# A change to a kernel

A Trainium2 kernel in Tile. Each change is traced through the code before it is run; then its result is given, and at the end why.

## The inputs

From the reference program:

~~~python
D_MODEL = 1024
BATCH = 1
SEQ = 512
DEPTH = 1
DEC_BATCH = 8
DEC_SEQ = 4
PAST_LEN = 2048
PAGE_SIZE = 128
A_HEADS = 8
A_HD = 64
A_WIDTH = A_HEADS * A_HD
MOBA_BLOCK = 256
MOBA_TOPK = 3
MOBA_QCHUNK = 32
HG_HEADS = 4
HG_DK = 128
HG_DV = 128
HG_KWIDTH = HG_HEADS * HG_DK
HG_WIDTH = HG_HEADS * HG_DV
HG_CHUNK = 64
D_FF = 2816
CONV_W = 3
N_BRANCH = 2
IN_SIZES = [A_WIDTH, A_WIDTH, A_WIDTH, HG_KWIDTH, HG_KWIDTH, HG_WIDTH, HG_WIDTH, D_MODEL, D_MODEL]
IN_COLS = sum(IN_SIZES)
IN_SPLITS = [int(s) for s in np.cumsum(IN_SIZES)[:-1]]
EPS = 1e-6
kernel_name = "moba_hgrn2_gated_parallel_hybrid_step"
_drawn_inputs = setup_inputs
def setup_inputs(seed: int = 0) -> dict:
    key = jax.random.key(seed)
    ks = jax.random.split(key, 24)
    f32 = jnp.float32
    n_pages = PAST_LEN // PAGE_SIZE
    n_used = DEC_BATCH * n_pages
    n_phys = n_used + n_used // 4
    def nrm(k, shape, s):
        return jax.random.normal(k, shape, f32) * s
    return {
        "x_prompt": nrm(ks[0], (BATCH, SEQ, D_MODEL), 1.0),
        "x_sample": nrm(ks[1], (DEC_BATCH, DEC_SEQ, D_MODEL), 1.0),
        "cache_k": nrm(ks[2], (DEPTH, n_phys, PAGE_SIZE, A_HEADS, A_HD), 1.0),
        "cache_v": nrm(ks[3], (DEPTH, n_phys, PAGE_SIZE, A_HEADS, A_HD), 1.0),
        "state_hgrn": nrm(ks[4], (DEPTH, DEC_BATCH, HG_HEADS, HG_DK, HG_DV), 0.5),
        "state_conv": nrm(ks[5], (DEPTH, DEC_BATCH, CONV_W - 1, D_FF), 1.0),
        "page_table": jax.random.permutation(ks[6], n_phys)[:n_used].reshape(DEC_BATCH, n_pages).astype(jnp.int32),
        "c_prompt": nrm(ks[7], (BATCH, D_MODEL), 1.0),
        "c_sample": nrm(ks[8], (DEC_BATCH, D_MODEL), 1.0),
        "norm1_g": 1.0 + nrm(ks[9], (DEPTH, D_MODEL), 0.05),
        "norm2_g": 1.0 + nrm(ks[10], (DEPTH, D_MODEL), 0.05),
        "w_ada": nrm(ks[11], (DEPTH, D_MODEL, 6 * D_MODEL), 0.5 * D_MODEL ** -0.5),
        "b_ada": nrm(ks[12], (DEPTH, 6 * D_MODEL), 0.01),
        "w_in": nrm(ks[13], (DEPTH, D_MODEL, IN_COLS), D_MODEL ** -0.5),
        "hgrn_lb_logits": nrm(ks[14], (DEPTH + 1, HG_KWIDTH), 0.1),
        "hg_norm_g": 1.0 + nrm(ks[15], (DEPTH, HG_WIDTH), 0.05),
        "w_a_out": nrm(ks[16], (DEPTH, A_WIDTH, D_MODEL), A_WIDTH ** -0.5),
        "w_b_out": nrm(ks[17], (DEPTH, HG_WIDTH, D_MODEL), HG_WIDTH ** -0.5),
        "w_o": nrm(ks[18], (DEPTH, D_MODEL, D_MODEL), D_MODEL ** -0.5),
        "w_up": nrm(ks[19], (DEPTH, D_MODEL, 2 * D_FF), D_MODEL ** -0.5),
        "conv_w": nrm(ks[20], (DEPTH, CONV_W, D_FF), CONV_W ** -0.5),
        "conv_b": nrm(ks[21], (DEPTH, D_FF), 0.01),
        "w_down": nrm(ks[22], (DEPTH, D_FF, D_MODEL), D_FF ** -0.5),
        "final_g": 1.0 + nrm(ks[23], (D_MODEL,), 0.05),
    }
def setup_inputs(seed=0):
    import zlib
    import numpy as np
    out = dict(_drawn_inputs(seed))
    spreads = {}
    factors = {'cache_k': 5.451, 'cache_v': 5.19, 'b_ada': 2.696, 'hg_norm_g': 8.0, 'conv_b': 35.841}
    for name, (base, spread) in spreads.items():
        noise = np.random.default_rng([zlib.crc32(name.encode()), seed]).standard_normal(out[name].shape)
        drawn = base * np.exp(spread * noise) if base else spread * noise
        out[name] = __import__('jax').numpy.asarray(drawn.astype(out[name].dtype))
    for name, factor in factors.items():
        out[name] = (out[name] * factor).astype(out[name].dtype)
    return out
~~~

## The kernel

This version passes the check below. Parts that the changes do not touch are left out, as marked.

~~~python
from contextlib import ExitStack
import numpy as np
import concourse.bass as bass
import concourse.tile as tile
from concourse import mybir
from concourse._compat import with_exitstack
F32 = mybir.dt.float32
F32R = mybir.dt.float32r
U32 = mybir.dt.uint32
I32 = mybir.dt.int32
AF = mybir.ActivationFunctionType
OP = mybir.AluOpType
AX = mybir.AxisListType
PSUM = bass.MemoryType.PSUM
D = 1024
KT = 8
SEQ = 512
NB = 8
TS = 4
HALF = 272
TOK = 544
A_H = 8
HD = 64
G_H = 4
NPAGE = 16
FT = 22
EPS = 1e-6
NEG = -1e30
NU = 14
NG = 3
LOADS = "s c a0 x w0 a1 a2 w1 a3"
STEPS = "A00 A01 A02 A03 C0 F0 Q0 P00 P01 Q1 P10 P11 Q2 P20 P21 Q31 P30 S00 N0 P31 N1 E0 L0d0 S01 G0 S02 L0p2 L0d1 A10 A11 A12 K00 K01 K02 K10 A13 C1 K11 F1 K12 G1 A20 A21 A22 A23 C2 K20 K21 F2 K22 G2 K30 K31 K32 S10 S11 S12 L1d1 L1d2 A30 L1d0 A31 A32 A33 C3 F3 K40 K41 K42 G3 K50 K51 K52 K60 K61 K62 K70 K71 K72"
STARTS = ((0, 2), (2, 2), (4, 2), (6, 2))
NWO = 6
NU0 = 5
FIN = ((0, 0, 1), (1, 1, 1), (0, 2, 2), (1, 4, 1), (0, 5, 2), (0, 7, 1))
PM = (1, 4)
# ... lines 38 to 47 stand in the diff
LEVELS = (64, 32, 16, 8, 4, 2, 1)
BASE = (16, 8, 4, 2, 1, 0)
def _consts():
    p = np.arange(128)
    cols = {}
    cols["ident"] = np.eye(128)
    cols["o128"] = np.full((128, 128), 1.0 / 128)
    b4, h4, q4 = p // 32, (p // 4) % 8, p % 4
    cols["diag"] = (h4[:, None] == (np.arange(512) // 64)[None, :])
    e = np.arange(16)
    cols["sel"] = (b4[:, None] == (e // 4)[None]) & (q4[:, None] == (e % 4)[None])
    own = np.full((128, 2, 8, 4), NEG)
    for g in range(2):
        for r in range(128):
            own[r, g, 4 * g + b4[r], : q4[r] + 1] = 0.0
    cols["own"] = own.reshape(128, 64)
    s, t = (p % 32)[:, None], np.arange(32)[None, :]
    m = []
    for h in BASE:
        if h == 0:
            m.append(s == t)
        else:
            m.append((s // (2 * h) == t // (2 * h)) & (s % (2 * h) < h) & (t % (2 * h) >= h))
    cols["base"] = np.stack(m, 1).reshape(128, -1)
    cols["blk"] = np.repeat((p // 32)[:, None] == np.arange(4)[None], 32, 1)
    cols["causal"] = np.where(np.arange(128)[None] <= p[:, None], 0.0, NEG)
    n = np.arange(8)
    cols["lt"] = np.tile((n[None, :] < n[:, None]).reshape(1, 64), (128, 1))
# ... lines 76 to 80 left out
    off, at = {}, 0
    for k, v in cols.items():
        off[k] = (at, v.shape[1])
        at += v.shape[1]
    return np.ascontiguousarray(np.concatenate([np.asarray(v, np.float32) for v in cols.values()], 1)), off
_CONST, _OFF = _consts()
class Paced:
# ... lines 88 to 99 left out
    def matmul(self, out, lhsT, rhs, **kw):
        n = 1
        for d in rhs.shape[1:]:
            n *= d
        self._add(lhsT, n, 0.00044 if lhsT.dtype == F32R else 0.00167)
        return self.eng.matmul(out, lhsT, rhs, **kw)
    def transpose(self, out, in_, ident):
        self._add(in_, in_.shape[0], 0.00085)
        return self.eng.transpose(out, in_, ident)
class Side:
    def __init__(self, gen, due=0.0, tiled=False):
        self.gen, self.due, self.tiled = gen, due, tiled
@with_exitstack
def layer_kernel(ctx, tc, i, o):
# ... lines 114 to 119 left out
    ps = ctx.enter_context(tc.tile_pool(name="psum", bufs=1, space=PSUM))
    def bank(tag, bufs):
        return ps.tile([128, 512], F32, name=tag, tag=tag, bufs=bufs)
    def gbank():
        return bank("g", NG)
    def sbank():
        return bank("s", 5 - NG)
    def msbank():
        return bank("ms", 1)
    def abank():
        return bank("acc", 1)
    def mbank():
        return bank("macc", 1)
    con = pC.tile([128, _CONST.shape[1]], F32, name="con")
    NI = 128
    def C(name):
        a, n = _OFF[name]
        return con[:, a:a + n]
    ident = C("ident")
# ... lines 139 to 158 left out
        raw = pW.tile([128, 4, 128], F32, name="wraw", tag="wraw", bufs=WR)
        wq[0].dma_start(raw[:, :n], src)
        count[0] += 1
        p, bufs = (extra[0], 1) if extra and count[0] % (WS + 1) == 0 else (pW, WS)
        hi = p.tile([128, 4, 128], F32R, name="whi", tag="whi", bufs=bufs)
# ... lines 164 to 168 left out
    def gemm_chunk(w, m, k0, nk, xh, xl, evac, halves, pts, wt=None):
        n = min(4, nk - k0)
        hi, lo = wt or weights(i[w][m, :, k0:k0 + n], n)
        for f in halves:
            if k0 == 0 and f not in pts:
                pts[f] = gbank()
            pt = pts[f][:, :HALF]
            for k in range(n):
                mh, ml = xh(k0 + k, f), xl(k0 + k, f)
                first, last = k0 + k == 0, k0 + k == nk - 1
                pe.matmul(pt, hi[:, k, :], mh, start=first, stop=False)
# ... lines 180 to 182 left out
                evac(f, pt)
    def gemm(w, m, nk, xh, xl, evac, halves=(0, 1), wt=None):
        pts = {}
        for c in range(0, nk, 4):
            gemm_chunk(w, m, c, nk, xh, xl, evac, halves, pts, wt and [t[:, c:c + 4] for t in wt])
    def half(f):
        return slice(f * HALF, (f + 1) * HALF)
    def rows(t):
        return lambda k, f: t[:, k, half(f)]
    def halves_of(t):
        return lambda k, f: t[:, f, k]
    def units_of(t):
        return lambda k, f: t[k][:, half(f)]
    sides = []
    def side(gen, lat=0.0, tiled=False):
        sides.append(Side(gen, pe.t + lat, tiled))
    def later(lat, fn):
        def gen():
            fn()
            return
            yield
        side(gen(), lat)
    def run(sd):
        try:
            y = next(sd.gen)
        except StopIteration:
            sides.remove(sd)
            return
        lat, sd.tiled = y if isinstance(y, tuple) else (y, False)
        sd.due = pe.t + lat
    def serve():
        while True:
            due = sorted((sd for sd in sides if sd.due <= pe.t), key=lambda sd: sd.due)
            flat = [sd for sd in due if not sd.tiled]
            if flat:
                run(flat[0])
            elif due and (len(due) > 1 or pe.t - due[0].due > SLACK or pe.mode[1] < 128):
                run(due[0])
            else:
                return
    def weave(main):
        for _ in main:
            serve()
    def finish_sides(*gens):
        while any(sd.gen in gens for sd in sides):
            serve()
            if sides and all(sd.due > pe.t for sd in sides):
                pe.t = min(sd.due for sd in sides)
            elif sides:
                pe.t += 0.5
    def pieces(w, m, nk, xh, xl, evac):
        pts = {}
        for c in range(0, nk, 4):
            n = min(4, nk - c)
            wt = weights(i[w][m, :, c:c + n], n)
            for f in range(2):
                gemm_chunk(w, m, c, nk, xh, xl, evac, (f,), pts, wt)
                yield
    def proj(m, evac):
        return pieces("w_in", m, 8, rows(hh), rows(hl), evac)
    held = [0]
    def split(hi, lo, x):
        copy_act(hi, x)
        tt(lo, x, hi.bitcast(F32), OP.subtract)
# ... lines 247 to 255 left out
    pX = tc.alloc_tile_pool(name="gates", bufs=1, reuse_waits="tile")
    tga = pX.tile([128, 8, TOK], F32, name="tga")
# ... lines 258 to 278 left out
    def ada_load(u, kp):
        k0, n = STARTS[u]
        for s in range(2):
            c0 = 128 * k0 % 512
            sync.dma_start(wada[u][2 * kp + s], i["w_ada"][2 * s + k0 // 4, kp][:, :, c0:c0 + 128 * n])
    def ada_mm(u, pa, kp):
        n = STARTS[u][1]
        for kk in range(2):
            k = 2 * kp + kk
            for g in range(4):
                pe.matmul(pa[32 * g:32 * g + 32, :64 * n], cs[:, k, :],
                          wada[u][2 * kp + g // 2][:, kk, 64 * n * (g % 2):64 * n * (g % 2) + 64 * n],
                          start=k == 0, stop=k == 7, skip_group_check=True)
# ... lines 292 to 295 left out
    def ada_finish(u, sm):
        k0, n = STARTS[u]
        c = n // 2
        kr = slice(k0, k0 + n)
        pt = sbank()
        for y in range(c):
            pe.transpose(pt[:, 128 * y:128 * y + 128], sm[:, 128 * y:128 * y + 128], ident)
# ... lines 303 to 310 left out
    def norm_finish(u):
        k0, n = STARTS[u]
        kr = slice(k0, k0 + n)
# ... lines 314 to 321 left out
        scale(k0)
        scale(k0 + 1)
        for kk in range(n):
            k = k0 + kk
            dve.scalar_tensor_tensor(prompt(hl[:, k]), prompt(xt[:, k]), modT[:, 0, k, 0:1],
                                     prompt(hh[:, k]).bitcast(F32), op0=OP.add, op1=OP.subtract)
            if kk == 0:
                split(hh[:, kr, 256:288], hl[:, kr, 256:288], hs0[:, kr])
# ... lines 330 to 343 left out
    for t in LOADS.split():
# ... lines 345 to 347 left out
        elif t[0] == "w":
            raws[int(t[1])] = early_load(int(t[1]))
        elif t == "x":
            for k in range(0, 8, 2):
                sync.dma_start(xt[:, k:k + 2], i["x"][:, k:k + 2])
        elif t == "s":
            sync.dma_start(sv, i["sv"])
        elif t == "c":
# ... lines 356 to 367 left out
    stat = [msbank(), abank()]
    for t in STEPS.split():
# ... lines 370 to 376 left out
        elif t[0] == "P":
            f = int(t[2])
            pe.matmul(stat[f][:, :HALF], ones0, sq[u][:, 0, half(f)], start=u == 0, stop=u == 3)
        elif t[0] == "N":
            act.activation(rs0[:, half(u)], stat[u][:, :HALF], AF.Ln, bias=eps)
        elif t[0] == "E":
            act.activation(rs0, rs0, AF.Exp, scale=-0.5)
            pool.tensor_tensor(hs0, xt[:, :, 256:288], rs0[:, None, 256:288].to_broadcast([128, 8, 32]), op=OP.mult)
        elif t[0] == "A":
            if t[2] == "0":
                pas[u] = mbank()
            ada_mm(u, pas[u], int(t[2]))
        elif t[0] == "C":
            sms[u] = ada_copy(u, pas[u])
        elif t[0] == "F":
            ada_finish(u, sms[u])
        elif t[0] == "G":
            norm_finish(u)
        elif t[0] == "S":
            for m in map(int, t[2:]):
                if (u, m) not in wts:
                    for y in range(3):
                        wts[u, y] = [(pW if u else p0).tile([128, 4, 128], F32R, name=n_, tag=n_, bufs=WS if u else 3)
                                     for n_ in ("whi", "wlo")]
                copy_act(wts[u, m][0], raws[u][m])
        elif t[0] == "L":
            for m in map(int, t[3:]):
                {"p": pool, "d": dve}[t[2]].tensor_tensor(wts[u, m][1], raws[u][m], wts[u, m][0].bitcast(F32), op=OP.subtract)
        elif t[0] == "K":
            if not early:
                early = [(0, {0: gbank(), 1: gbank()}), (1, {0: gbank(), 1: abank()}), (2, {0: sbank(), 1: msbank()})]
# ... lines 408 to 410 left out
    pU = tc.alloc_tile_pool(name="units", bufs=1, side="right", reuse_waits="tile")
    def free(n):
        held[0] -= n
    def unit(name, dt=F32):
        held[0] += 1
        return pU.tile([128, TOK], dt, name=name, tag="u", bufs=NU)
# ... lines 417 to 420 left out
    pM = tc.alloc_tile_pool(name="moba", bufs=1, reuse_waits="tile")
    extra.append(pM)
    qbd = pM.tile([128, 4, NB, 32], F32, name="qbd")
    vs = pM.tile([128, 4, 32], F32, name="vs")
    ks = pM.tile([128, 4, 32], F32, name="ks")
    vst = pM.tile([32, 512], F32, name="vst")
    qT, kT, vtm, vts, halfway = {}, {}, {}, {}, {}
# ... lines 428 to 444 left out
    def k_evac(m):
        def f_(f, pt):
            t = part("kT", m, f, kT)
            copy_act(t[:, half(f)], pt)
            if f:
                sync.dma_start(o["kT"][:, m], kT[m])
                dve.tensor_copy(ks[:, m], kT[m][:, 256:288])
        return f_
    def v_evac(m):
        def f_(f, pt):
# ... lines 455 to 457 left out
            if f:
                sync.dma_start(o["vT"][:, m], vts[m])
                dve.tensor_copy(vs[:, m], vts[m][:, 256:288])
                later(LT, lambda: turn(m, vtm, "vtm"))
        return f_
    def turn(m, to, name):
        tb = gbank()
        for t in range(4):
            pe.transpose(tb[:, 128 * t:128 * t + 128], vts[m][:, col(t):col(t) + 128], ident)
        to[m] = unit(name)
        dve.tensor_copy(to[m][:, :512], tb)
# ... lines 469 to 472 left out
    order = tc.manual_schedule(engines={pe.engine})
    order.__enter__()
    for _ in proj(3, q_evac(3)):
        pass
    issued = {}
    def page_load(out, src, pat, n):
        key = (0, 1, 0, 1, 0)[sum(map(len, issued.values())) % 5]
        eng = pool if key else sync
        past = issued.setdefault(key, [])
        def go():
            return eng.value_load(page[0:1, n:n + 1], min_val=0, max_val=src.shape[0] - 1)
        if len(past) >= 8:
            with tc.issue_after(past[-8]):
                r = go()
        else:
            r = go()
        past.append(eng.dma_start(out, src[bass.ds(r, 1)].rearrange(pat)).ins)
    S = {}
    def pages(src, pat, g, j):
        ts = []
        for b_ in range(4):
            t = pM.tile([128, 2, 512], F32, name="pg", tag="pg", bufs=NPG)
            for e in range(2):
                page_load(t[:, e], i[src], pat, (4 * g + b_) * NPAGE + 2 * j + e)
            ts.append(t)
# ... lines 498 to 506 stand in the diff
            d["pt"] = msbank()
        pt = d["pt"][:, c0:c0 + 256]
        kt = pages("K", "o p h t -> (o p) (h t)", g, j)
        for hp in range(4):
            for b_ in (3, 2, 1, 0):
                pe.matmul(pt[32 * b_:32 * b_ + 32, :], qbd[:, hp, 4 * g + b_, :], kt[b_][:, :, 128 * hp:128 * hp + 128],
# ... lines 513 to 521 stand in the diff
                          ks[:, hp],
                          start=hp == 0, stop=hp == 3, skip_group_check=True)
        own = pM.tile([128, 32], F32, name="own", tag="own", bufs=1)
        tt(own, po[:, :32], C("own")[:, 32 * g:32 * g + 32], OP.add)
        bs, bm = d["bs"], d["bm"]
        lo_, hi_ = bs[:, None, :].to_broadcast([128, 8, 8]), bs[:, :, None].to_broadcast([128, 8, 8])
        c1 = pM.tile([128, 8, 8], F32, name="c1", tag="c1", bufs=1)
        c2 = pM.tile([128, 8, 8], F32, name="c2", tag="c2", bufs=1)
        tt(c1, lo_, hi_, OP.is_gt)
        tt(c2, lo_, hi_, OP.is_equal)
        tt(c2, c2, C("lt").rearrange("p (n m) -> p n m", n=8), OP.mult)
        tt(c1, c1, c2, OP.add)
        rk = pM.tile([128, 8], F32, name="rk", tag="rk", bufs=1)
        dve.tensor_reduce(rk, c1, axis=AX.X, op=OP.add)
        dve.tensor_scalar(rk, rk, 2.5, NEG, op0=OP.is_gt, op1=OP.mult)
        mx = pM.tile([128, 10], F32, name="mx", tag="mx", bufs=1)
        tt(mx[:, :8], bm, rk, OP.add)
        dve.tensor_reduce(mx[:, 8:9], own, axis=AX.X, op=OP.max)
        dve.tensor_reduce(mx[:, 9:10], mx[:, :9], axis=AX.X, op=OP.max)
        dve.tensor_scalar(rk, rk, mx[:, 9:10], 0.125, op0=OP.subtract, op1=OP.mult)
        dve.tensor_scalar(mx[:, 9:10], mx[:, 9:10], -0.125, None, op0=OP.mult)
        l9 = pM.tile([128, 10], F32, name="l9", tag="l9", bufs=2)
        for n in range(8):
            v = d["s"][:, 256 * n:256 * n + 256]
            act.activation(v, v, AF.Exp, bias=rk[:, n:n + 1], scale=0.125, accum_out=l9[:, n:n + 1])
        po_ = pM.tile([128, 32], F32, name="pown", tag="pown", bufs=1)
        act.activation(po_, own, AF.Exp, bias=mx[:, 9:10], scale=0.125, accum_out=l9[:, 8:9])
# ... lines 549 to 618 stand in the diff
            return pU.tile([128, TOK], F32R, name=tag + "r", tag=tag, bufs=bufs)[:, :512]
        qs, ks = [tile("EX", 2) for _ in range(2)], [tile("hs", 3) for _ in range(2)]
        kl = [tile("k2", 1), tile("hs", 3)]
        for h2, r in enumerate(rs):
            q, k = qT[m][r, :512], prompt(kT[m][r])
            copy_act(qs[h2][r], q)
            copy_act(ks[h2][r].rearrange("p (f c) -> p f c", f=2), k)
            copy_act(ks[h2][rs[1 - h2]].rearrange("p (f c) -> p f c", f=2), k)
            tt(qs[h2][rs[1 - h2]], q, qs[h2][r].bitcast(F32), OP.subtract)
            for r_ in rs:
                tt(kl[h2][r_].rearrange("p (f c) -> p f c", f=2), k,
                   ks[h2][r].bitcast(F32).rearrange("p (f c) -> p f c", f=2), OP.subtract)
        free(2)
        return qs, ks, kl
    def attend_scores(q, qs, ks, kl):
        nk = 128 * (q + 1)
        w = max(256, nk)
        pts = [sbank() for _ in range(2)]
        for h2 in range(2):
            c = slice(128 * q, 128 * q + 128)
            pe.matmul(pts[h2][:, :w], qs[h2][:, c], ks[h2][:, :w], start=True, stop=False)
            pe.matmul(pts[h2][:, :w], qs[h2][:, c], kl[h2][:, :w], start=False, stop=True)
        ps_ = []
        for h2 in range(2):
            pt = pts[h2]
            tt(pt[:, nk - 128:nk], pt[:, nk - 128:nk], C("causal"), OP.add)
# ... lines 645 to 653 left out
    def attend_transpose(q, ps_):
        nk = 128 * (q + 1)
        pTs = []
        for h2 in range(2):
            tb = sbank()
            for j in range(q + 1):
                pe.transpose(tb[:, 128 * j:128 * j + 128], ps_[h2][:, 128 * j:128 * j + 128], ident)
            pTs.append(own("eb", 2))
            copy_act(pTs[h2][:, :nk], tb[:, :nk])
        return pTs
    def attend_values(m, q, acc, pTs):
        for j in range(q + 1):
            for h2 in (1, 0):
                pe.matmul(acc[64 * h2:64 * h2 + 64, 128 * q:128 * q + 128], vtm[m][:, 128 * j + 64 * h2:128 * j + 64 * h2 + 64],
                          pTs[h2][:, 128 * j:128 * j + 128], start=j == 0, stop=j == q, skip_group_check=True)
        if q == 3:
            oa[m] = unit("oa")
            for f in range(2):
                dve.tensor_copy(oa[m][:, pcol(f)], acc[:, 256 * f:256 * f + 256])
            free(1)
    def attention():
        past, parts = None, {}
        for m in range(4):
            if m not in parts:
                while m not in qT or m not in kT:
# ... lines 679 to 685 left out
            acc = None
            for q in range(4):
# ... lines 688 to 690 left out
                if q == 3 and m + 1 in qT and m + 1 in kT:
                    parts[m + 1] = attend_split(m + 1)
                yield 3.0 + 0.8 * q
                acc = acc or abank()
                pTs = attend_transpose(q, ps_)
                while m not in vtm:
                    yield 1.0
                past = (m, q, acc, pTs)
# ... lines 699 to 701 left out
    F, K, Q, V, G2, ob = {}, {}, {}, {}, {}, {}
# ... lines 703 to 718 left out
    def hi_evac(m):
        def f_(f, pt):
# ... lines 721 to 724 left out
            if f:
                vi_done.append(m)
                later(LT, lambda: turn(m, V, "V"))
# ... lines 728 to 739 left out
    base = C("base").rearrange("p (l t) -> p l t", t=32).bitcast(U32)
# ... lines 741 to 749 left out
    eb, el, Ab, big, pb, ops, Aj, Sj = {}, {}, {}, {}, {}, {}, {}, {}
    def rec_decay(j):
# ... lines 752 to 758 left out
        dve.tensor_tensor_scan(F[j], C("reset"), F[j], 0.0, op0=OP.mult, op1=OP.add)
    def rec_ends(j):
# ... lines 761 to 767 left out
        Ab[j] = pC.tile([128, 4, 32], F32, name="Ab", tag="Ab", bufs=2)
# ... lines 769 to 771 left out
        k2 = own("k2", 1)
        pb_, pk_ = (prompt(x).rearrange("p f (n w) -> p f n w", w=128) for x in (b, k2))
        tt(pk_, pb_[:, :, :, 127:128].to_broadcast([128, 2, 2, 128]), pb_, OP.subtract)
        sb_, sk_ = (x[:, 256:288].rearrange("p (b t) -> p b t", t=4) for x in (b, k2))
        tt(sk_, sb_[:, :, 3:4].to_broadcast([128, 8, 4]), sb_, OP.subtract)
        act.activation(k2, k2, AF.Exp)
        tt(k2, k2, K[j], OP.mult)
        dve.tensor_copy(K2s[:, j], k2[:, 256:288])
        later(8.0, lambda: rec_turn(j, k2))
    def rec_turn(j, k2):
        tb = gbank()
        for c in range(4):
            pe.transpose(tb[:, 128 * c:128 * c + 128], k2[:, col(c):col(c) + 128], ident)
        k2t = own("hs", 3)[:, :512]
        copy_act(k2t, tb)
        later(2.0, lambda: rec_state(j, k2t))
    def rec_state(j, k2t):
        if j not in V:
            later(1.0, lambda: rec_state(j, k2t))
            return
        tb = gbank()
        for c in range(4):
            cs_ = slice(128 * c, 128 * c + 128)
            pe.matmul(tb[:, cs_], k2t[:, cs_], V[j][:, 128 * c:128 * c + 128], start=True, stop=True)
        S_ = own("hs", 3)[:, :512].rearrange("p (c d) -> p c d", c=4)
        dve.tensor_copy(S_[:, 0], tb[:, :128])
        for c in range(1, 4):
            dve.scalar_tensor_tensor(S_[:, c], S_[:, c - 1], el[j][:, c:c + 1], tb[:, 128 * c:128 * c + 128],
# ... lines 800 to 802 left out
    def level_side(t, h, side=None):
        p = list(t.ap[0])
        w = 2 * h
        n, off = w if side is None else h, h if side else 0
        blocks = [[w, TOK // w]] if h <= 2 else [[288, 2], [w, 256 // w]]
        mid = side == "mid"
# ... lines 809 to 823 left out
    def level_mm(j, li):
        h = (LEVELS + (0,))[li]
        L, R = ops[j, li]
        if h == 64:
            big[j] = sbank()
            for c in range(4):
                a = col(c)
                pe.matmul(big[j][0:64, 64 * c:64 * c + 64], L[:, a:a + 64], R[:, a + 64:a + 128],
                          start=True, stop=True, skip_group_check=True)
            return
        if h == 32:
            for c in range(4):
                for y in range(2):
                    a = col(c) + 64 * y
                    pe.matmul(big[j][64 * y:64 * y + 32, 256 + 32 * c:288 + 32 * c], L[:, a:a + 32],
                              R[:, a + 32:a + 64], start=True, stop=True, skip_group_check=True)
# ... lines 840 to 844 left out
        for c in range(4):
            for y in range(4):
                a = col(c) + 32 * y
                pe.matmul(pb[j][32 * y:32 * y + 32, z + 32 * c:z + 32 * c + 32], L[:, a:a + 32], R[:, a:a + 32],
                          start=True, stop=True, skip_group_check=True)
        r = slice(32 * j, 32 * j + 32)
        zs = 384 + 32 * (bi % 3)
        if h <= 2:
            pe.matmul(pb[j][r, zs:zs + 32], L[:, 256:288], R[:, 256:288], start=True, stop=True,
                      skip_group_check=True)
# ... lines 855 to 858 left out
    def rec_gather(j):
        Aj[j] = own("hs", 3)[:, :512].rearrange("p (c d) -> p c d", c=4)
        tt(Aj[j].rearrange("p c (y t) -> p c y t", y=4), Ab[j][:, :, None, :].to_broadcast([128, 4, 4, 32]),
           C("blk").rearrange("p (y t) -> p y t", y=4)[:, None].to_broadcast([128, 4, 4, 32]), OP.mult)
# ... lines 863 to 866 left out
        later(3.5, lambda: rec_out(j))
    def rec_out(j):
        if j not in Sj:
            later(1.0, lambda: rec_out(j))
            return
        po = abank()
        for c in range(4):
            cs_ = slice(128 * c, 128 * c + 128)
            pe.matmul(po[:, cs_], V[j][:, 128 * c:128 * c + 128], Aj[j][:, c], start=True, stop=c == 0)
            if c:
                pe.matmul(po[:, cs_], Sj[j][:, c - 1], eb[j][:, col(c):col(c) + 128], start=False, stop=True)
        free(3)
        ob[j] = unit("ob")
        act.activation(prompt(ob[j]), po.rearrange("p (f c) -> p f c", f=2), AF.Copy, scale=0.5)
    def recur():
        n = len(LEVELS) + 1
        steps = [(j, li) for j in range(G_H) for li in range(n)]
        ready = 0
        def get(upto):
            nonlocal ready
            while ready < min(upto, len(steps)):
                j, li = steps[ready]
                if li == 0 and j not in K:
                    if j not in F or j not in Q or 3 not in oa:
                        return
                    rec_decay(j)
                level_ready(j, li)
                if li == 1:
                    rec_ends(j)
                ready += 1
# ... lines 897 to 903 stand in the diff
            get(x + 3)
            if li == 4 and j + 1 in F and j + 1 in Q:
                rec_decay(j + 1)
            yield LV, True
        while len(ob) < G_H:
            yield 1.0
    def ada_rest(sl, v0):
        pa = mbank()
        for k in range(8):
            w = pT_.tile([128, 4, 512], F32, name="wadl", tag="wadl", bufs=2)
            act.dma_start(w, i["w_adl"][sl, k])
            yield ADA, True
            for g in range(4):
                pe.matmul(pa[32 * g:32 * g + 32, :], cs[:, k, :], w[:, g, :], start=k == 0, stop=k == 7,
                          skip_group_check=True)
        sm = pT_.tile([128, 512], F32, name="smr", tag="wadl", bufs=2)
        dve.tensor_copy(sm, pa)
        yield 1.5
        pt = gbank()
        for c in range(4):
            pe.transpose(pt[:, 128 * c:128 * c + 128], sm[:, 128 * c:128 * c + 128], ident)
        pv = pt.rearrange("p (c g r) -> p c g r", c=4, g=4)
        for c in range(4):
            for v in range(2):
                tt(modT[:, v0 + v, slice(c, 8, 4), :], pv[:, c, 2 * v:2 * v + 2, :9],
                   bada[:, v0 + v, slice(c, 8, 4), None].to_broadcast([128, 2, 9]), OP.add)
    def gate_evac(t, m):
        def f_(f, pt):
            act.activation(t[:, m, f * HALF:(f + 1) * HALF], pt, AF.Tanh, scale=0.5)
        return f_
    wq[0] = {"act": act, "sync": sync, "pool": pool}[WQ]
    jobs = {}
    for m in range(8):
        jobs["a%d" % m] = proj(28 + m, gate_evac(tga, m))
        jobs["b%d" % m] = proj(36 + m, lambda f, pt, m=m: gate_evac(tgb, m)(f, pt))
    for m in range(4):
        jobs["k%d" % m], jobs["v%d" % m] = proj(4 + m, k_evac(m)), proj(8 + m, v_evac(m))
        jobs["f%d" % m], jobs["q%d" % m] = proj(16 + m, hf_evac(m)), proj(12 + m, hq_evac(m))
        jobs["i%d" % m], jobs["g%d" % m] = proj(20 + m, hi_evac(m)), proj(24 + m, hg_evac(m))
    def ya_evac(m):
        def f_(f, pt):
            sl = slice(f * HALF, (f + 1) * HALF)
            dve.scalar_tensor_tensor(tga[:, m, sl], tga[:, m, sl], 1.0, pt, op0=OP.add, op1=OP.mult)
        return f_
    mb, at, rec = moba(), attention(), recur()
    for g in (mb, at, rec):
        side(g)
    NEEDS = dict(k=1, v=2, f=1, q=1, i=2, g=1)
    first, spare = ORDER.split(), SPARE.split()
    def open_jobs():
# ... lines 954 to 960 stand in the diff
                if all(sd.tiled for sd in sides if sd.due <= pe.t):
                    pe.t += SLACK
                yield
    weave(open_jobs())
    if DBG:
        print("pages done at", pe.t, first, spare, held)
    extra.clear()
    pM.release()
    pT_ = tc.alloc_tile_pool(name="rec", bufs=1, reuse_waits="tile")
    tgb = pT_.tile([128, 8, TOK], F32, name="tgb")
    oah = pT_.tile([128, 4, TOK], F32R, name="oah")
    obh = pT_.tile([128, 4, TOK], F32R, name="obh")
    oal, obl = {}, {}
    for j in range(4):
        dve.tensor_copy(oa[j][:, 256:288], oas[:, j])
        oal[j] = unit("oal", F32R)
        split(oah[:, j], oal[j], oa[j])
        free(1)
    def ada_late():
        yield from ada_rest(0, 2)
        yield from ada_rest(1, 4)
        dve.scalar_tensor_tensor(modT[:, 4], modT[:, 4], 1.0, n2g[:, :, None].to_broadcast([128, 8, 9]),
                                 op0=OP.add, op1=OP.mult)
    def recur_sample():
        bsel = C("bsel")
        while len(vi_done) < G_H:
            yield 1.0
        tb = gbank()
        pe.transpose(tb[:, :128], vi.rearrange("p h t -> p (h t)"), ident)
        copy_act(Vs, tb[:, :128])
        while len(ob) < G_H:
            yield 1.0
        stacks = []
        for x, n_, order in ((K2s, "k2x", (0, 2)), (vi, "vx", (0, 1))):
            tb = sbank()
            for j in range(G_H):
                pe.transpose(tb[:32, 128 * j:128 * j + 128], x[:, j], ident)
            st = pU.tile([128, TOK], F32R, name=n_, tag="hs", bufs=3)[:, :512]
            for q in order:
                copy_act(st[32 * q:32 * q + 32], tb[:32])
            q = 3 - sum(order)
            tt(st[32 * q:32 * q + 32], tb[:32], st[:32].bitcast(F32), OP.subtract)
            stacks.append(st)
        k2x, vx = stacks
        pis = [abank(), msbank()]
        for p in range(0, G_H, 2):
# ... lines 1007 to 1014 left out
            for g in range(2):
                for j, s0 in s0s.items():
                    pe.matmul(pis[g][32 * j:32 * j + 32, :], QEs[:, j], s0[:, 4 * g:4 * g + 4], start=True, stop=True,
                              skip_group_check=True)
            for g in range(2):
# ... lines 1020 to 1022 left out
                for j, pn in pns.items():
                    for b_ in range(4):
                        bb = 4 * g + b_
                        dve.scalar_tensor_tensor(s0s[j][:, bb], s0s[j][:, bb], EBl[:, j, bb:bb + 1],
                                                 pn[:, 128 * b_:128 * b_ + 128], op0=OP.mult, op1=OP.add)
# ... lines 1028 to 1030 left out
        om = pT_.tile([128, NB, 128], F32, name="om2", tag="rv", bufs=2)
        for g in range(2):
            gs = slice(4 * g, 4 * g + 4)
            tt(om[:, gs], pis[g].rearrange("p (b d) -> p b d", b=4), bsel[:, gs, None].to_broadcast([128, 4, 128]), OP.mult)
        osum = pT_.tile([128, 128], F32, name="osum")
        dve.tensor_reduce(osum, om.rearrange("p b d -> p d b"), axis=AX.X, op=OP.add)
        Abd = pT_.tile([128, 4, 32], F32, name="Abd")
        tt(Abd, As[:, None, :].to_broadcast([128, 4, 32]), C("blk").rearrange("p (y t) -> p y t", y=4), OP.mult)
        yield 4.0
        po = abank()
        pe.matmul(po[:, :128], osum, ident, start=True, stop=False)
        pe.matmul(po[:, :128], Vs, Abd.rearrange("p y t -> p (y t)"), start=False, stop=True)
        for j in range(G_H):
            act.activation(ob[j][:, 256:288], po[:, 32 * j:32 * j + 32], AF.Copy, scale=0.5)
        rr = [pT_.tile([128, 2, TOK], F32, name="rr", tag="s0", bufs=2) for _ in range(2)]
        for j in range(G_H):
            sq = own("EX", 2)
            sq_ = act.activation(sq, ob[j], AF.Square)
            yield (2.0 if j == 0 else 1.2)
            for f in range(2):
                pn = sbank()
                pe.matmul(pn[:, :HALF], C("o128"), sq[:, half(f)], start=True, stop=True)
                dve.tensor_scalar(rr[j // 2][:, j % 2, half(f)], pn[:, :HALF], EPS, None, op0=OP.add)
        with tc.issue_after(sq_.ins):
            act.preload_act_table_set(LNEXP)
        for y in range(2):
            act.activation(rr[y], rr[y], AF.Ln)
        for y in range(2):
            act.activation(rr[y], rr[y], AF.Exp, scale=-0.5)
        for j in range(G_H):
            tt(ob[j], ob[j], rr[j // 2][:, j % 2], OP.mult)
    def last_jobs():
        for n_ in first + spare + LAST.split():
            yield from jobs[n_]
        for m in range(8):
            yield from pieces("w_a", m, 4, rows(oah), units_of(oal), ya_evac(m))
    su, al_ = recur_sample(), ada_late()
    side(al_)
    side(su)
    weave(last_jobs())
    if DBG:
        print("projections done at", pe.t, [sd.gen for sd in sides])
    finish_sides(su, al_, rec)
    order.__exit__(None, None, None)
    hg5 = pT_.tile([128, 4], F32, name="hg5")
    dve.tensor_scalar(hg5, hgg, 0.5, None, op0=OP.mult)
    for j in range(4):
        dve.scalar_tensor_tensor(ob[j], ob[j], hg5[:, j:j + 1], G2[j], op0=OP.mult, op1=OP.mult)
        obl[j] = unit("obl", F32R)
        split(obh[:, j], obl[j], ob[j])
    mh, ml = hh, hl
    x2 = tga.rearrange("p m c -> p (m c)").rearrange("p (f k c) -> p f k c", f=2, k=8)
    def yb_evac(m):
        def f_(f, pt):
            sl = slice(f * HALF, (f + 1) * HALF)
            dve.scalar_tensor_tensor(tgb[:, m, sl], tgb[:, m, sl], 1.0, pt, op0=OP.add, op1=OP.mult)
            if f:
                pool.tensor_tensor(tgb[:, m], tga[:, m], tgb[:, m], op=OP.add)
                copy_act(mh[:, m], tgb[:, m], scale=0.5)
                dve.scalar_tensor_tensor(ml[:, m], tgb[:, m], 0.5, mh[:, m].bitcast(F32),
                                         op0=OP.mult, op1=OP.subtract)
                if m % 4 == 3:
                    sync.dma_start(x2[:, m // 4], i["x"][:, :, half(m // 4)])
        return f_
# ... lines 1095 to 1097 left out
    pR = tc.alloc_tile_pool(name="ffn", bufs=1, side="right", reuse_waits="tile")
# ... lines 1099 to 1101 left out
    p4 = tc.alloc_tile_pool(name="conv", bufs=1, side="right", reuse_waits="tile")
# ... lines 1103 to 1108 left out
    def residual(m, f, pt, vec, pool_):
# ... lines 1110 to 1124 left out
        elif m < 7:
# ... lines 1126 to 1128 left out
    def rstd(f, pool_):
        pn = sbank()
        for e, sq in enumerate(sqa[f]):
            pe.matmul(pn[:, :HALF], C("o128"), sq, start=e == 0, stop=e == 1)
# ... lines 1133 to 1136 left out
    def norm2(f):
# ... lines 1138 to 1145 left out
        split(h2h[:, f, :, sc], h2l[:, f, :, sc], hsm)
# ... lines 1147 to 1160 left out
            raw = pW.tile([128, 4, 128], F32, name="wraw", tag="wraw", bufs=WR)
# ... lines 1162 to 1166 left out
    def by_halves(w, nk, xh, xl, vec, pool_, tail):
        t = None
        for f in range(2):
            for m in range(8):
                gemm(w, m, nk, xh, xl, lambda f_, pt: residual(m, f_, pt, vec, pool_), halves=(f,),
                     wt=None if w != "w_o" or m < 8 - NWO else wo[m] if f else wo_load(m))
                for _ in range(2):
                    if t:
                        next(t, None)
# ... lines 1176 to 1187 left out
    st = p4.tile([128, FT, 16], F32, name="st")
    sync.dma_start(st, i["sconv"])
# ... lines 1190 to 1192 left out
    def u_evac(j):
        def f_(f, pt):
            if not f:
                U = us[j] = p4.tile([128, US], F32, name="U", tag="U", bufs=UB)
                dve.memset(U[:, 0:2], 0.0)
                dve.tensor_copy(U[:, 514:].rearrange("p (b s) -> p b s", s=6)[:, :, 0:2],
                                st[:, j].rearrange("p (b s) -> p b s", s=2))
# ... lines 1200 to 1215 left out
    def v2_evac(j):
        def f_(f, pt):
# ... lines 1218 to 1223 left out
            split(ah[:, j, sl], al[:, j, sl], g)
# ... lines 1225 to 1239 left out
    def final(f):
        r = rstd(f, p5)
        yield
        for n_, (eng, m, n) in enumerate(FIN):
# ... lines 1244 to 1249 left out
            (act if n_ % 2 else sync).dma_start(o["yT"][:, m:m + n, half(f)], x)
# ... lines 1251 to 1257 left out
_OUTS = {"yT": (128, 8, TOK), "kT": (128, 4, TOK), "vT": (128, 4, TOK), "Sp": (G_H, 128, 128),
         "Ss": (G_H, 128, NB, 128), "cT": (128, FT, 18)}
def _layout(a):
# ... lines 1261 to 1278 left out
    d["V"] = a["cache_v"][0].reshape(-1, 128, 512)
# ... lines 1280 to 1284 left out
def kernel(**inputs):
    import concourse.bacc as bacc
    from concourse.bass_utils import run_bass_kernel_spmd
# ... lines 1288 to 1305 left out
~~~

## The check

Each version is built for the chip and then run in the instruction-level simulator with its race detector on. The run must end, and the outputs must be finite and agree with the reference within bounds. A version can fail by a data race, a semaphore race, a deadlock, NaN or inf, wrong values, a read of memory that it has not written, or a refusal by the build. The simulator fills memory that was never written with NaN and refuses most reads of bytes that still belong to an earlier tile. Tile gives a tile its slot at its first write; tiles of one tag take their slots in the order in which the code first writes them, while other ready work may be reordered; a deadlock over slots is found when the kernel is built.

## Change 1, to the kernel above

~~~diff
--- before.py
+++ after.py
@@ -38,10 +38,10 @@
 UB = 4
 WQ = "sync"
 LNEXP = "natural_log_exp_and_others"
-DBG = True
+DBG = False
 NPG = 9
 WR, WS = 4, 3
-SLACK, LT, SETS, LV, ADA = 3.0, 3.0, 6.0, 3.2, 3.6
+SLACK, LT, SETS, LV, ADA = 2.5, 3.0, 7.2, 3.2, 3.6
 ORDER = "k0 v0 k1 k2 k3 v1 v2 v3 f0 q0 i0 f1 q1 i1 f2 q2 i2 f3 q3 i3"
 SPARE = "a0 a1 a2 a3 a4 a5 a6 a7 g0 g1 g2 g3"
 LAST = "b0 b1 b2 b3 b4 b5 b6 b7"
@@ -498,9 +498,9 @@
         return ts
     def moba_scores(g, j):
         if j == 0:
-            S[g] = dict(s=pM.tile([128, 2048], F32, name="S", tag="S", bufs=1),
+            S[g] = dict(s=tga.rearrange("p m c -> p (m c)")[:, 2304:4352] if g else pM.tile([128, 2048], F32, name="S"),
                         bs=pM.tile([128, 8], F32, name="bs", tag="bs", bufs=2),
-                        bm=pM.tile([128, 8], F32, name="bm", tag="bm", bufs=2))
+                        bm=pM.tile([128, 8], F32, name="bm", tag="bm", bufs=2), pT=[], sets=0, all=False)
         d = S[g]
         c0 = 256 * (j % 2)
         if c0 == 0:
@@ -513,9 +513,10 @@
                           start=hp == 0, stop=hp == 3, skip_group_check=True)
         act.activation(d["s"][:, 256 * j:256 * j + 256], pt, AF.Copy, accum_out=d["bs"][:, j:j + 1])
         dve.tensor_reduce(d["bm"][:, j:j + 1], pt, axis=AX.X, op=OP.max)
+        d["all"] = j == 7
     def moba_softmax(g):
         d = S[g]
-        po = msbank()
+        po = gbank()
         for hp in range(4):
             for b_ in range(4):
                 pe.matmul(po[32 * b_:32 * b_ + 32, :32], qbd[:, hp, 4 * g + b_, :],
@@ -549,70 +550,73 @@
         dve.tensor_reduce(l9[:, 9:10], l9[:, :9], axis=AX.X, op=OP.add)
         dve.reciprocal(l9[:, 9:10], l9[:, 9:10])
         yield 9.0
-        tb = msbank()
+        tb = gbank()
         pe.transpose(tb[:32, :128], po_, ident)
         pot = pM.tile([32, 128], F32, name="pot", tag="pot", bufs=1)
         dve.tensor_copy(pot, tb[:32, :128])
         d["rl"], d["pot"] = l9[:, 9:10], pot
-    def moba_transpose(g):
+    def moba_weights(g):
         d = S[g]
-        d["pT"] = []
+        while not d["all"] or 3 not in kT:
+            yield 1.0
+        yield from moba_softmax(g)
         for st in range(4):
-            tb = msbank()
+            while g and S[0]["sets"] < 2 * st + 2:
+                yield 1.0
+            tb = gbank()
             for j in range(4):
                 c0 = 512 * st + 128 * j
                 pe.transpose(tb[:, 128 * j:128 * j + 128], d["s"][:, c0:c0 + 128], ident)
             pT = pM.tile([128, 4, 128], F32, name="pT", tag="pT", bufs=4)
             copy_act(pT, tb.rearrange("p (j r) -> p j r", j=4))
             d["pT"].append(pT)
-            yield 1.8
-    def moba_values(g):
+            yield 1.5
+    def moba_own():
+        while 3 not in vtm:
+            yield 1.0
+        tb = gbank()
+        for m in range(4):
+            pe.transpose(tb[:32, 128 * m:128 * m + 128], vs[:, m], ident)
+        dve.tensor_copy(vst, tb[:32, :])
+    def moba_values(g, j):
         d = S[g]
-        acc = mbank()
-        for j in range(8):
-            vt = pages("V", "o t d -> (o t) d", g, j)
-            for e in (1, 0):
-                for b_ in (3, 2, 1, 0):
-                    pe.matmul(acc[32 * b_:32 * b_ + 32, :], d["pT"][j // 2][:, 2 * (j % 2) + e, 32 * b_:32 * b_ + 32],
-                              vt[b_][:, e], start=j == 0 and e == 1, stop=False, skip_group_check=True)
-            if j < 7:
-                yield SETS, True
+        if j == 0:
+            d["acc"] = mbank()
+        vt = pages("V", "o t d -> (o t) d", g, j)
+        for e in (1, 0):
+            for b_ in (3, 2, 1, 0):
+                pe.matmul(d["acc"][32 * b_:32 * b_ + 32, :], d["pT"][j // 2][:, 2 * (j % 2) + e, 32 * b_:32 * b_ + 32],
+                          vt[b_][:, e], start=j == 0 and e == 1, stop=False, skip_group_check=True)
+        d["sets"] = j + 1
+        if j < 7:
+            return
         for b_ in range(4):
-            pe.matmul(acc[32 * b_:32 * b_ + 32, :], d["pot"][:, 32 * b_:32 * b_ + 32], vst,
+            pe.matmul(d["acc"][32 * b_:32 * b_ + 32, :], d["pot"][:, 32 * b_:32 * b_ + 32], vst,
                       start=False, stop=True, skip_group_check=True)
         om = pM.tile([128, 2, 512], F32, name="om", tag="pg", bufs=NPG)[:, 0]
-        dve.scalar_tensor_tensor(om, acc, d["rl"], C("diag"), op0=OP.mult, op1=OP.mult)
-        yield 3.0
-        tb = msbank()
+        dve.scalar_tensor_tensor(om, d["acc"], d["rl"], C("diag"), op0=OP.mult, op1=OP.mult)
+        later(3.0, lambda: moba_out(g, om))
+    def moba_out(g, om):
+        tb = gbank()
         for hp in range(4):
             pe.matmul(tb[:, 16 * hp:16 * hp + 16], om[:, 128 * hp:128 * hp + 128], C("sel"), start=True, stop=True)
         dve.tensor_copy(oas[:, :, 16 * g:16 * g + 16], tb[:, :64].rearrange("p (h e) -> p h e", h=4))
+        S[g]["out"] = True
     def moba():
-        for j in range(8):
-            moba_scores(0, j)
-            yield SETS, True
-        while 3 not in kT:
-            yield 1.5, True
-        yield from moba_softmax(0)
-        yield from moba_transpose(0)
-        while 3 not in vtm:
-            yield 1.5
-        tb = msbank()
-        for m in range(4):
-            pe.transpose(tb[:32, 128 * m:128 * m + 128], vs[:, m], ident)
-        dve.tensor_copy(vst, tb[:32, :])
-        yield 1.0, True
-        j = 0
-        for y in moba_values(0):
-            yield y
-            if j < 8:
-                moba_scores(1, j)
-                yield SETS, True
-            j += 1
-        yield 1.0, True
-        yield from moba_softmax(1)
-        yield from moba_transpose(1)
-        yield from moba_values(1)
+        side(moba_own())
+        at = pe.t
+        for what in (moba_scores, moba_values):
+            for g in range(2):
+                for j in range(8):
+                    while what is moba_values and len(S[g]["pT"]) <= j // 2:
+                        yield 1.0
+                    what(g, j)
+                    if what is moba_scores and j == 7:
+                        side(moba_weights(g))
+                    at = max(at + SETS, pe.t + 1.5)
+                    yield at - pe.t, True
+        while "out" not in S[1]:
+            yield 1.0
     rs = [slice(0, 64), slice(64, 128)]
     def attend_split(m):
         def tile(tag, bufs):
@@ -897,7 +901,7 @@
         for x, (j, li) in enumerate(steps):
             while ready <= x:
                 get(x + 2)
-                yield (1.0 if ready <= x else 9.0), True
+                yield (1.0, False) if ready <= x else (9.0, True)
             level_mm(j, li)
             if li == n - 1:
                 rec_gather(j)
@@ -954,7 +958,7 @@
         while mb in [sd.gen for sd in sides] or at in [sd.gen for sd in sides]:
             if first and held[0] + NEEDS[first[0][0]] <= NU:
                 yield from jobs[first.pop(0)]
-            elif spare and (spare[0][0] != "g" or held[0] + 6 <= NU):
+            elif spare and (spare[0][0] != "g" or held[0] + 6 <= NU) and (spare[0] < "a4" or len(S.get(1, {"pT": ()})["pT"]) == 4):
                 yield from jobs[spare.pop(0)]
             else:
                 pe.t = max(pe.t, min(sd.due for sd in sides))
~~~

### Trace

**Step 1. The hunks in order.**
- Constants: `DBG` off, `SLACK` 2.5, `SETS` 7.2.
- `moba_scores`: S for g=1 becomes columns 2304:4352 of `tga`. S for g=0 is its own `pM` tile. New keys are `pT`, `sets` and `all`.
- `moba_softmax`: `po` and `tb` move from tag "ms" (1 bank) to tag "g" (`NG = 3` banks).
- `moba_transpose` becomes `moba_weights`, a side generator with gbank transposes. `moba_own` becomes a side that writes `vst`.
- `moba_values(g, j)` handles one set per call; `moba_out` is queued through `later`.
- `moba()` now runs 16 score sets and then 16 value sets.
- `recur` yields an untiled poll.
- `open_jobs` holds spare jobs from `a4` onward until `pT` of g=1 has four entries.

**Step 2. Does S(1) in `tga` fit, and does it collide with the gates?** `tga` has 8 x 544 = 4352 columns, so 2304:4352 is in bounds and 2048 wide. Index 4 covers 2176:2720, so `a0` to `a3` end at 2176 and are disjoint. `a4` to `a7` overlap. The gate `spare[0] < "a4" or len(...) == 4` lets "a0".."a3" through, and "g0" also compares greater. Four `pT` entries mean that all transposes reading S(1) have already been issued, and Tile orders the later tanh writes after those reads. Both views are F32. This closes on the gate.

**Step 3. Are the new names set before they are read?** `S[1]` is created at `moba_scores(1, 0)`, before any value set, and `S.get(1, {"pT": ()})` covers the earlier time. `weights(1)` reads `S[0]["sets"]`, which is initialised to 0. `d["acc"]` is made at j=0. `pT[j // 2]` is guarded by `len(S[g]["pT"]) <= j // 2`. `d["pot"]` and `d["rl"]` are set before the first `pT` append, because `yield from moba_softmax(g)` precedes the transposes. These close.

**Step 4. Is `vst` written before value set 7 reads it?** `moba_values(0, 7)` reads `vst` without any check that `moba_own` has run, and `moba_own` waits for `3 not in vtm`. In `ORDER`, v3 is the eighth job. A job is 8 k-steps x 2 halves, with three products of 272 columns if the elided lines add the low parts, so about 6 units of paced time. Eight jobs are near 48. Set 7 of g=0 cannot come before roughly 23 x 7.2 = 165. The order rests on pacing, not on a guard, but the margin is large and set 7 probably follows.

**Step 5. Slots of `pT`, four buffers.** g=0 fills four. For g=1, st=0 requires `S[0]["sets"] >= 2`, so values 0 and 1, the readers of the first `pT`, are already earlier on TensorE. The same holds at st=1 with 4, st=2 with 6 and st=3 with 8. Each release therefore lies ahead in the TensorE order, and no cycle arises here.

**Step 6. Slots of "pg", nine.** Sets (0,6) and (0,7) take 8 and `om` takes the ninth. Set (1,0) reuses (0,6). `om` is freed by `moba_out`, and even if (1,1) comes first, `om` 1 + 4 + 4 = 9 fits. (1,2) reuses (1,0), whose matmuls are already issued. This closes.

**Step 7. "ms" and "macc".** Only scores now use "ms" during this phase. One tile serves j=0 and j=1, and its readers are the activation and the max. acc(1) waits for `om` of g=0, which needs nothing later on TensorE beyond set (0,7). There is no cycle.

**Step 8. Single-buffer tiles now shared by two overlapping softmaxes.** Formerly `moba_softmax(1)` ran after `moba_values(0)` had ended. Now it starts when scores (1,7) end, before values (0,0).
- `own`, `mx`, `rk`: readers of g=0 finish within softmax(0). Fine.
- `pown`: freed by the transpose of `po_`(0), earlier in TensorE order or ahead without dependence on `po_`(1). Fine.
- `l9`: two buffers, one for each group. Fine.
- `pot`: `tag="pot", bufs=1`. pot(0) is last read by `d["pot"][:, 32 * b_:32 * b_ + 32]` in `moba_values(0, 7)`. So `dve.tensor_copy(pot, tb[:32, :128])` for g=1 must wait for the matmuls of set (0,7).

**Step 9. What does that wait hold?** The source of that copy is `tb = gbank()`. Softmax(1) issues its transpose about 9 units after scores (1,7), near values (0,1). Set (0,7) follows about 50 units later. Over that span one of the three "g" banks stays occupied by `tb`, leaving two.

**Step 10. Who else takes "g" meanwhile?** `pieces` opens `pts[0]` at c=0, f=0, `pts[1]` at c=0, f=1, and keeps both until c=4. After the second yield of each job both remaining banks are therefore open accumulations. If `serve()` at that point runs a side that calls `gbank()`, a fourth bank is needed. Such sides exist in the window: `weights(1)` at st=0, 1 and 2, when sets reaches 2, 4 and 6, and any `turn` of an i job. TensorE order is fixed by `tc.manual_schedule(engines={pe.engine})`, so that transpose would block TensorE. The two gemm banks need c=4 matmuls behind it, and `tb` needs set (0,7) behind it. That is a closed cycle over slots.

**Step 11. Does a side land on that yield?** Each job has four yields, and one of them has both banks open. `weights(1)` becomes eligible right after a value set, at whatever yield that set was served. At least three such events fall in the window, plus turns. Jobs may be idle when `held[0]` blocks `first` and `a0` to `a3` are spent, because `a4` waits for all four `pT`. In that case the side runs with no open banks. `Paced` costs and several evac lines are left out, so the phase cannot be fixed exactly.

**Step 12. Remaining places.** `yield (1.0, False) if ready <= x else (9.0, True)` parses as a conditional between two tuples, which `run` accepts. The end test `"out" not in S[1]` is met by `moba_out(1)`. The `at - pe.t` delay stays positive through the max. These are sound.

**Step 13. Weighing.** The `tga` alias closes on the spare gate, and `vst` is likely to be ordered by pacing. The strongest fault is the `pot` slot: it pins a "g" bank across most of the value sets of group 0, while projections hold the other two and sides ask for a fourth. It depends on schedule phase, but several chances exist, so a slot deadlock at build time is forecast, with real room for a pass.

Verdict before the run: it deadlocks (chance of passing: 42 in 100).

### Result

The version deadlocked.

~~~text
DeadlockException: Deadlock detected!
Tile Ab_7122 (needed by I-7123, InstMemset from kernel.py::773) is waiting for a slot of tag 'Ab' (without tag= or offset=, a tile's tag is its name) of pool 'const' (bufs=2); all of that tag's slots are held by Ab_5078, Ab_6436.
Tile g_3990 (needed by I-3991, InstMatmult from kernel.py::108) is waiting for a slot of tag 'g' (without tag= or offset=, a tile's tag is its name) of pool 'psum' (bufs=3); all of that tag's slots are held by g_3710, g_3735, g_3894.
Tile whi_4414 (needed by I-4416, InstActivation from kernel.py::152) is waiting for a slot of tag 'whi' (without tag= or offset=, a tile's tag is its name) of pool 'weights' (bufs=3); all of that tag's slots are held by whi_3999, whi_4046, whi_4249.
Tile whi_4837 (needed by I-4839, InstActivation from kernel.py::152) is waiting for a slot of tag 'whi' (without tag= or offset=, a tile's tag is its name) of pool 'moba' (bufs=1); all of that tag's slots are held by whi_4203.
Tile pg_4454 (needed by I-4474, InstDMACopy from kernel.py::489) is waiting for a slot of tag 'pg' (without tag= or offset=, a tile's tag is its name) of pool 'moba' (bufs=9); all of that tag's slots are held by pg_4109, pg_4130, pg_4151, pg_4172, pg_4290, pg_4311, pg_4332, pg_4353, pg_4433.
Tile pot_3896 (needed by I-3897, InstTensorCopy from kernel.py::556) is waiting for a slot of tag 'pot' (without tag= or offset=, a tile's tag is its name) of pool 'moba' (bufs=1); all of that tag's slots are held by pot_2412.
Tile wraw_4914 (needed by I-4915, InstDMACopy from kernel.py::160) is waiting for a slot of tag 'wraw' (without tag= or offset=, a tile's tag is its name) of pool 'weights' (bufs=4); all of that tag's slots are held by wraw_4412, wraw_4565, wraw_4835, wraw_4868.
If the tiles on a line above must be live at the same time, raise bufs= for their tag or give some of them another tag.
  line 1297, in kernel: with tile.TileContext(nc, schedule_with_timeline_sim=True) as tc:
~~~

## Why change 1 failed

Another version passed the same check. Against the failing version (the hunks that bear on the fault; 4 others are left out):

~~~diff
--- before.py
+++ after.py
@@ -552,7 +554,7 @@
         yield 9.0
         tb = gbank()
         pe.transpose(tb[:32, :128], po_, ident)
-        pot = pM.tile([32, 128], F32, name="pot", tag="pot", bufs=1)
+        pot = pM.tile([32, 128], F32, name="pot", tag="pot", bufs=2)
         dve.tensor_copy(pot, tb[:32, :128])
         d["rl"], d["pot"] = l9[:, 9:10], pot
     def moba_weights(g):
~~~

The message shows `pot_3896` waiting for the only slot of `tag="pot", bufs=1`, held by `pot_2412`. The last readers of the first `pot` are the matmuls on `d["pot"]` at the end of `moba_values(0, 7)`. In the failing version `moba_weights(1)` starts after the eighth score set of group 1, before any value set, so `dve.tensor_copy(pot, tb[:32, :128])` for group 1 must wait for value set 7 of group 0.

Its source `tb`, likely `g_3894`, keeps one of three "g" banks. `g_3710` and `g_3735` are likely the two open accumulations of a projection. `I-3991` comes through `return self.eng.transpose(out, in_, ident)`, so a side's transpose asked for a fourth bank; which side is not pinned. `tc.manual_schedule(engines={pe.engine})` fixes TensorE's order, with the projection's closing matmuls and value set 7 behind that transpose. The cycle closes; the `pg`, `whi`, `wraw` and `Ab` waits are likely consequences.

The starting kernel ran `yield from moba_softmax(1)` only after `moba_values(0)` had ended, so one slot sufficed. `bufs=2` gives each group its own `pot`, lets the copy run and frees the bank: a cure. The rule that decides is the slot rule in the message, with the order from the code.

On a chip. The build stops while the instructions are being ordered, so no program exists and nothing reaches a chip.

The trace in hindsight. Steps 8 to 10 decided it: the single `pot` slot, the pinned "g" bank and the fixed TensorE order are the cycle reported. Recounted: 8 x 2 x 3 x 272 x 0.00044 is 5.74 per job for the columns alone; value set 7 of group 0 falls 8 x 7.2 = 57.6 after the last score set, about 48.6 after the transpose that follows the 9.0 yield. Step 11 left open whether a side meets both open banks, resting on elided `Paced` costs; the result settles that a transpose found no bank. Step 4's third product per k also rested on left-out lines, and its `vst` order on pacing; the printed hunk of the repair adds no guard there, its 4 other hunks are not shown, and the passing version shows no fault from it.

To carry over. When a serial generator is split so that two groups overlap, check each `bufs=1` tile for a last reader in the earlier group that now comes after the later group's write, and count which shared PSUM banks that waiting write pins under a fixed TensorE order.
